# A change to a kernel

A Trainium2 kernel in raw Bass. Each change is traced through the code before it is run; then its result is given, and at the end why.

## The inputs

From the reference program:

~~~python
D_MODEL = 1024
BATCH = 1
SEQ = 512
DEPTH = 2
N_MIXERS = 2
HEAD_DIM_A = 64
DIL_GROUPS = ((128, 1), (512, 4), (2048, 16))
HEADS_PER_GROUP_A = 6
N_HEADS_A = HEADS_PER_GROUP_A * len(DIL_GROUPS)
WIDTH_A = N_HEADS_A * HEAD_DIM_A
N_BUCKETS = 32
T5_MAX_DISTANCE = 1024
N_HEADS_B = 16
QK_NOPE_DIM = 64
QK_ROPE_DIM = 32
V_HEAD_DIM = 64
Q_LORA_RANK = 256
KV_LORA_RANK = 128
WIDTH_B = N_HEADS_B * V_HEAD_DIM
IN_B = Q_LORA_RANK + KV_LORA_RANK + QK_ROPE_DIM + WIDTH_B
ROPE_THETA = 10000.0
Q_BLOCK = 128
DEPTH_A = (DEPTH + N_MIXERS - 1) // N_MIXERS
DEPTH_B = DEPTH // N_MIXERS
DEEPNORM_ALPHA = (2.0 * DEPTH) ** 0.25
DEEPNORM_BETA = (8.0 * DEPTH) ** -0.25
LN_EPS = 1e-5
RMS_EPS = 1e-6
NEG_INF = -1e30
N_META = 16
D_RNN = D_MODEL
LRU_HEADS = 16
LRU_HEAD_DIM = D_RNN // LRU_HEADS
CONV_A = 4
LRU_C = 8.0
D_CONV = D_MODEL
CONV_B = 3
N_GROUPS = 4
EXPERTS_PER_GROUP = 8
N_EXPERTS = N_GROUPS * EXPERTS_PER_GROUP
TOP_K = 2
D_EXPERT = D_MODEL // 2
BLK = 128
def setup_inputs(seed=0):
    out = dict(first_inputs(seed))
    for name, value in second_inputs(seed + 1).items():
        if name != "x":
            out[name + "_2"] = value
    return out
def setup_inputs(seed=0):
    import zlib
    import numpy as np
    out = dict(_drawn_inputs(seed))
    spreads = {}
    factors = {'c': 2.848,
     'rel_bias': 8.0,
     'ada_b': 8.0,
     'a_w_in': 4.845,
     'a_w_out': 6.33,
     'b_w_in': 2.958,
     'b_q_norm': 8.0,
     'b_w_uq': 8.0,
     'b_kv_norm': 8.0,
     'b_w_out': 2.967,
     'lru_conv_b_2': 3.353,
     'lru_b_a_2': 41.419,
     'lru_b_i_2': 21.352,
     'moe_b_group_2': 5.532,
     'moe_b_expert_2': 17.858}
    for name, (base, spread) in spreads.items():
        noise = np.random.default_rng([zlib.crc32(name.encode()), seed]).standard_normal(out[name].shape)
        drawn = base * np.exp(spread * noise) if base else spread * noise
        out[name] = __import__('jax').numpy.asarray(drawn.astype(out[name].dtype))
    for name, factor in factors.items():
        out[name] = (out[name] * factor).astype(out[name].dtype)
    return out
~~~

## The kernel

This version passes the check below. Parts that the changes do not touch are left out, as marked.

~~~python
from collections import deque
from contextlib import ExitStack
import numpy as np
import concourse.bass as bass
from concourse import mybir
F32 = mybir.dt.float32
BF16 = mybir.dt.bfloat16
I32 = mybir.dt.int32
U32 = mybir.dt.uint32
ALU = mybir.AluOpType
ACT = mybir.ActivationFunctionType
AX = mybir.AxisListType
P = 128
D = 1024
DC = D // P
S = 512
# ... lines 17 to 20 left out
HPG = 6
# ... lines 22 to 33 left out
SCALE_B = float(QW) ** -0.5
NE = 32
# ... lines 36 to 39 left out
CAP = 64
HEAVY = 7
FIXED = 2
NBS = NE + HEAVY
NPR = (NBS + 1) // 2
NOVER = 16
NBLK = NBS + NOVER
EMPTY = 1 << 12
# ... lines 48 to 65 left out
        step = dil // 4 if g == 2 else 1
# ... lines 67 to 106 left out
STREAM = plan_slabs()
TURN = {k: n for n, k in enumerate(STREAM)}
def place_slabs():
    slot, use, prev, last, ring_at = [], [], [], {}, 0
# ... lines 111 to 123 left out
        last[s] = n
# ... lines 125 to 150 left out
    after = [[order[i - 1]] if i else [] for i in range(len(order))]
# ... lines 152 to 205 left out
def build(nc, a, out):
    with ExitStack() as ctx:
        def sb(name, shape, dt=F32):
            return ctx.enter_context(nc.sbuf_tensor(name, shape, dt))
        def sem(name):
            return ctx.enter_context(nc.semaphore(name))
# ... lines 212 to 217 left out
        before = sb("before", [P, P], BF16)
# ... lines 219 to 232 left out
        slot_tok = arena[:, 24784:24784 + NBLK].bitcast(I32)
        half_id = arena[:, 24848:24848 + NBLK].bitcast(I32)
        pair_tok = arena[:, 24904:24904 + NPR].bitcast(I32)
        row_cols = arena[:, 24924:24924 + 4 * DC].rearrange("p (l i c) -> p l i c", l=2, i=2)
# ... lines 237 to 242 left out
        ps = ctx.enter_context(nc.psum_tensor("ps", [P, 8, 512], F32))
        def at(o, n):
            return arena[:, o:o + n]
        X = at(0, 5 * D).rearrange("p (t d) -> p t d", d=D)
        HT = at(6144, DC * TM).rearrange("p (c t) -> p c t", t=TM)
        R0 = 10368
        M0 = R0 + 1920
# ... lines 250 to 294 left out
        xeT = [at(M0 + 2048 + 1024 * i, 1024).rearrange("p (c t) -> p c t", t=P) for i in range(2)]
        zg = [at(M0 + 4096 + 256 * i, 256) for i in range(2)]
        hs = [at(M0 + 4608 + 256 * i, 256) for i in range(2)]
        hb = [at(M0 + 5120 + 256 * i, 256).rearrange("p (c h t) -> p h c t", c=2, h=2) for i in range(2)]
        yo = [at(M0 + 5632 + 512 * i, 512) for i in range(2)]
        yin = [at(R0 + 2 * D * i, 2 * D).rearrange("p (k d) -> p k d", k=2) for i in range(5)]
# ... lines 301 to 303 left out
        RT = M0 + 4224
# ... lines 305 to 308 left out
        ohb = at(RT + 800, 80).bitcast(BF16).rearrange("p (t n) -> p t n", n=NE)
# ... lines 310 to 320 left out
        place_i = at(25184 + 3 * NE, 20).bitcast(I32)
        rank = at(25184 + 4 * NE, NE)
        slot_of = at(M0 + 20, 10).rearrange("p (t k) -> p t k", k=2)
        place = at(M0, 10 * 2)
# ... lines 325 to 331 stand in the diff
        assign_no = at(R0 + 15160, 10)
        part_no = at(R0 + 15170, 1)
        ovf = at(RT + 1250, NOVER + 1)
        prow = at(R0, P)
# ... lines 336 to 340 left out
        meta_x = X[:, 4, :]
        squared = at(6144, D)
# ... lines 343 to 346 left out
        x1_d = dram("x1_rows", [S, D])
        h_d = [dram(f"h_rows{l}", [(TM, S)[l], D]) for l in range(2)]
        ya_d = [dram(f"assignment_rows{l}", [2 * (TM, S)[l], D]) for l in range(2)]
# ... lines 350 to 354 left out
        consts_in, numbers_set, hot_ready = sem("consts_in"), sem("numbers_set"), sem("hot_ready")
# ... lines 356 to 360 left out
        vec_own, act_own = sem("vec_own"), sem("act_own")
# ... lines 362 to 371 left out
        lnp_in, row_cols_in = sem("lnp_in"), sem("row_cols_in")
# ... lines 373 to 378 left out
        fac_in, fac_exp = sem("fac_in"), sem("fac_exp")
        s_ready, root_ready = sem("s_ready"), sem("root_ready")
        lam_a, lam_b = sem("lam_a"), sem("lam_b")
        rw_in, h_out = sem("rw_in"), sem("h_out")
# ... lines 383 to 389 stand in the diff
        yo_sent = [sem(f"yo_sent{i}") for i in range(2)]
        yin_in = [sem(f"yin_in{t}") for t in range(5)]
        alpha_done, scale_ready = sem("alpha_done"), sem("scale_ready")
# ... lines 393 to 399 left out
        def bank(name):
            return 2 * (JOB[name] % 2)
        def tokens(tile):
            return slice(0, META) if tile == 4 else slice(META + P * tile, META + P * (tile + 1))
        def rows_of(tile):
            return META if tile == 4 else P
# ... lines 406 to 425 left out
            g, b = LN0 + 8 * (k - 1) + c, LN0 + 40 + 8 * (k - 1) + c
            return cols[:, g:g + 1], cols[:, b:b + 1]
        def turned_whole(k, t):
# ... lines 429 to 434 stand in the diff
            return ps[:, 4 + 2 * (n % 2) + h, :]
        def done(eng, name):
            eng.wait_ge(proj_done, JOB[name] + 1)
# ... lines 438 to 441 left out
        def spread(ap, at_dim, n):
            dims = [list(x) for x in ap.ap]
            return bass.AP(ap.tensor, ap.offset, dims[:at_dim] + [[0, n]] + dims[at_dim:])
# ... lines 445 to 453 left out
        def load_params(eng, which):
            for name, src in which:
                eng.dma_start(prow[PROWS[name]:PROWS[name] + src.shape[0], :], src).then_inc(prow_in, 16)
        block = ctx.enter_context(nc.Block())
        def consumed(turn):
# ... lines 459 to 462 left out
            last = {
# ... lines 464 to 510 left out
        def expert_slab(turn, w):
            return shaped(turn, DC, FE) if w < 2 else shaped(turn, 2, 2 * D)
        def landed(eng, turn):
            eng.wait_ge(slab_landed[SLOT[turn]], 16 * USE[turn])
        def SENT(l, par):
            return 16 * ((NBS * (l + 1) + 1 - par) // 2)
        @block.sync
        def _(sp):
            def dense(turn):
                if PREV[turn] is not None:
                    sp.wait_ge(*consumed(PREV[turn]))
                src = source(*STREAM[turn])
                sp.dma_start(shaped(turn, src.shape[1], src.shape[2]), src).then_inc(slab_landed[SLOT[turn]], 16)
            def experts(l):
                chosen, first = {}, TURN[("expert", l, (0, 0))]
                for _, _, (at_, w) in expert_stream(l):
                    turn = TURN[("expert", l, (at_, w))]
                    if (at_, w) == (FIXED, 0):
                        sp.wait_ge(order_ready, l + 1)
                    if at_ < FIXED:
                        chosen[at_] = at_
                    elif w == 0:
                        chosen[at_] = sp.value_load(order_i[RANK[at_]:RANK[at_] + 1, 0:1], min_val=0, max_val=NE - 1)
                    if PREV[turn] is not None:
                        sp.wait_ge(*consumed(PREV[turn]))
                    if turn == first + RING:
                        sp.wait_ge(*((yT_ready, DC) if l == 0 else (comb_done, COMBINED[(3, 3)] + 1)))
                    if turn == first + RING + 1:
# ... lines 539 to 545 stand in the diff
                        dense(turn)
                o, base = ov[l], first + RING - 1
                sp.wait_ge(y_ready, NBS * (l + 1))
                sp.wait_ge(route_ready, l + 1)
                n_over = sp.value_load(over_i[0:1, NOVER:NOVER + 1], min_val=0, max_val=NOVER)
                with sp.If(n_over > 0):
                    for j in range(NOVER):
                        with sp.If(n_over > j):
                            if j:
                                sp.wait_ge(o["y"], j)
                            e = sp.value_load(over_i[0:1, j:j + 1], min_val=0, max_val=NE - 1)
                            for w in range(3):
                                sp.dma_start(expert_slab(base + w, w), expert_source(l, e, w)).then_inc(o["w"], 16)
                            sp.wait_ge(o["out"], 16 * (j + 1))
                        with sp.Else():
                            sp.nop()
                with sp.Else():
                    sp.nop()
                for par in range(2):
                    sp.wait_ge(yo_sent[par], SENT(l, par))
                for t in ((4, 0, 1, 2, 3), range(NT))[l]:
                    r = rows_of(t)
                    sp.dma_start(yin[t][0:r], ya_d[l][2 * P * t:2 * P * t + 2 * r, :].rearrange("(p k) d -> p k d", k=2))\
                      .then_inc(yin_in[t], 16)
            load_params(sp, PARAMS[:5])
# ... lines 571 to 573 left out
            sp.dma_start(x_first, a["x"][0].rearrange("(t p) d -> p t d", p=P)).then_inc(x_in, 16)
# ... lines 575 to 577 left out
            for t in range(5):
                sp.wait_ge(yin_in[t], 16)
# ... lines 580 to 583 left out
        def _(pe):
            count = [0]
            def begin(name, ahead=0):
                n = count[0] + ahead
                assert JOBS[n] == name, (JOBS[n], name)
                if n >= 2:
                    pe.wait_ge(proj_free[n % 2], n // 2)
                return ps[:, 2 * (n % 2), :], ps[:, 2 * (n % 2) + 1, :]
# ... lines 592 to 598 left out
            def turn_tile(k, t):
                n = TURNED[(k, t)]
                r = rows_of(t)
                src = x_first if k == 0 else X
# ... lines 603 to 905 left out
            def scores_b(u):
                h, t = unit_b(u)
                U = NUA + u
# ... lines 909 to 920 left out
            def pv_b(u, ks):
                h, t = unit_b(u)
                U = NUA + u
# ... lines 924 to 981 left out
            parts_c = [(shaped(turns[k // 4], 4, D), k % 4) for k in range(DC)]
            meta_banks = begin("metaC")
# ... lines 984 to 989 left out
            def meta_out():
                taken(pe, "metaC")
                pe.wait_ge(fold_meta_set, 1)
                b0, b1 = begin("outC_4")
                pe.matmul(b0[0:META, :], fold_meta, meta_parts[:, 0:512], start=True, stop=True).then_inc(half_out, 1)
                end(pe.matmul(b1[0:META, :], fold_meta, meta_parts[:, 512:D], start=True, stop=True))
# ... lines 996 to 1004 left out
            def route(l):
                tiles = range(5 if l == 0 else 4)
                pe.wait_ge(onehot_ready, l + 1)
                b0, _ = begin(f"ranks{l}")
# ... lines 1009 to 1019 stand in the diff
                    r = rows_of(i // 2)
                    pe.wait_ge(hot_ready, (0, 10)[l] + i + 1)
                    ins = pe.matmul(b0[:, 0:NBLK], row_hot[0:r, i, :], block_hot[0:r, i, :], start=False, stop=i == n - 1)
                end(ins)
            def turn_rows(rows, n):
                for c in range(DC):
                    o = P * (c % 4)
                    ins = pe.transpose(ps[:, c // 4, o:o + n], rows[0:n, c:D:DC], ident[0:n, 0:n])
                return ins
            def wide(w, j, rows_t, bank_):
                for k in range(DC):
                    for i in range(2):
                        ins = pe.matmul(ps[CAP * i:CAP * (i + 1), bank_, 256 * j:256 * (j + 1)], rows_t[:, k, :],
                                        w[:, k, 256 * i:256 * (i + 1)], start=k == 0, stop=k == DC - 1)
                return ins
            def turn_hidden(src, bank_):
                for c in range(2):
                    ins = pe.transpose(ps[:, bank_, P * c:P * (c + 1)], src[:, c:256:2], ident[:])
                return ins
            def down(w, hidden, bank_):
                for k in range(FC):
                    for i in range(2):
                        o = D * (k % 2) + 512 * i
                        ins = pe.matmul(ps[CAP * i:CAP * (i + 1), bank_, :], hidden[:, k // 2, k % 2, :], w[:, k // 2, o:o + 512],
                                        start=k == 0, stop=k == FC - 1)
# ... lines 1045 to 1051 stand in the diff
            def block_in(l, n):
                B = NBS * l + n
                tg, tu = (TURN[("expert", l, (BLOCKS[n][0], w))] for w in range(2))
# ... lines 1055 to 1066 stand in the diff
                B = NBS * l + n
                if B >= 2:
                    pe.wait_ge(hb_ready, B - 1)
                pe.wait_ge(hs_ready, B + 1)
                turn_hidden(hs[B % 2], 4 + B % 2).then_inc(tg_ready, 1)
            def block_out(l, n):
                B = NBS * l + n
# ... lines 1074 to 1079 left out
            def over_blocks(l):
# ... lines 1081 to 1083 left out
                with pe.If(n_over > 0):
                    for j in range(NOVER):
                        with pe.If(n_over > j):
                            pe.wait_ge(o["x"], 16 * (j + 1))
                            turn_rows(xe[0], CAP).then_inc(o["xt"], 1)
                            pe.wait_ge(o["xc"], DC * (j + 1))
                            pe.wait_ge(o["w"], 48 * (j + 1))
                            wide(expert_slab(base, 0), 0, xeT[0][:, :, 0:CAP], 2)
                            wide(expert_slab(base + 1, 1), 1, xeT[0][:, :, 0:CAP], 2).then_inc(o["g"], 1)
# ... lines 1093 to 1097 left out
                        with pe.Else():
                            pe.nop()
                with pe.Else():
                    pe.nop()
# ... lines 1102 to 1111 stand in the diff
                    block_turn(l, n)
                    if n % 2 and n + 3 < NBS:
                        turn_pair(l, (n + 3) // 2)
                block_out(l, NBS - 1)
                pe.wait_ge(yo_ready, NBS * (l + 1))
# ... lines 1117 to 1158 left out
        def job_bank(name, n=512):
            return ps[:, bank(name), 0:n]
# ... lines 1161 to 1169 left out
        def _(act):
            own = [0]
            def mark(ins):
                own[0] += 1
                ins.then_inc(act_own, 1)
            def settle():
                act.wait_ge(act_own, own[0])
            def free(ins, name):
                ins.then_inc(proj_free[JOB[name] % 2], 1)
# ... lines 1179 to 1187 left out
            act.activation(csilu[:, 0, :], cols[:, PROWS["c"]:PROWS["c"] + DC], ACT.Tanh, scale=0.5).then_inc(lam_a, 1)
# ... lines 1189 to 1192 left out
            def turn_copy(k, t):
                n = TURNED[(k, t)]
                r = rows_of(t)
                for h in range(2 if turned_whole(k, t) else 1):
                    act.wait_ge(turned, 2 * n + 1 + h)
                    src = turn_bank(n, h)
                    for c in range(4):
                        scale, bias = turn_scales(k, t, 4 * h + c)
# ... lines 1201 to 1263 left out
            def qkv_out(g, i):
# ... lines 1265 to 1268 left out
                if i < 6:
                    dst = (q_g if i < 3 else k_g)[g][:, i % 3, :]
                    src = job_bank(name)
                    if g:
                        dst, src = tiles4(dst), by_residue(src)
# ... lines 1274 to 1276 left out
            def silu_tanh(name, dst, n=512):
                done(act, name)
                act.activation(dst, job_bank(name, n), ACT.Tanh, scale=0.5).then_inc(silu_ready, 1)
            def pt_copy(U, pT):
# ... lines 1281 to 1284 left out
                act.activation(pT[U % 4][:, 0:w], ps[:, (6, 1)[U % 2], 0:w], ACT.Copy).then_inc(pt_copied, 1)
            for i in range(10):
                qkv_out(0, i)
            for u in range(NUA + 1):
                if u < NUA:
                    g, h, n = UNITS_A[u]
                    act.wait_ge(max_ready, u + 1)
                    sp = scores_sb[u % 3]
# ... lines 1293 to 1318 left out
            for c in range(3):
                done(act, f"lat_{c}")
                act.activation(sgB[:, c, :], job_bank(f"lat_{c}"), ACT.Square).then_inc(lat_sq, 1)
# ... lines 1322 to 1359 left out
            for u in range(NUB + 2):
                if u < NUB:
                    U = NUA + u
                    act.wait_ge(max_ready, U + 1)
                    act.wait_ge(pt_ready, U - 2)
                    act.activation(scores_sb[U % 3], ps[:, 4 + U % 2, :], ACT.Exp, bias=nmax[:, 4 + U % 4:5 + U % 4],
                                   scale=SCALE_B, accum_out=dsum[:, U % 4:U % 4 + 1]).then_inc(scores_read, 1)
# ... lines 1367 to 1377 left out
            def lru_decay(c):
                if c >= 2:
                    act.wait_ge(yT_ready, c - 1)
                for name, dst, hbias in ((f"ra_{c}", sT, 0), (f"ri_{c}", gx, 1)):
                    done(act, name)
                    free(act.activation(halves(dst[:, c % 2, :]), job_pair(name, 264), ACT.Tanh, scale=0.5,
                                        bias=half_b[:, hbias, c:c + 1]), name)
                taken(act, f"ra_{c}")
                mark(act.activation(root[:, c % 2, :], sT[:, c % 2, :], ACT.Tanh, scale=lamc[:, 0, c:c + 1], bias=lamc[:, 0, c:c + 1]))
                settle()
                act.activation(sT[:, c % 2, :], sT[:, c % 2, :], ACT.Exp, scale=lamc[:, 1, c:c + 1], bias=lamc[:, 1, c:c + 1])\
                   .then_inc(s_ready, 1)
                act.activation(root[:, c % 2, :], root[:, c % 2, :], ACT.Sqrt, scale=-1.0).then_inc(root_ready, 1)
            for c in range(DC):
# ... lines 1392 to 1396 left out
                act.activation(tB, tB, ACT.Tanh, scale=GELU_C).then_inc(gelu_th, 1)
# ... lines 1398 to 1400 left out
                free(act.activation(halves(upad[:, 3:TM + 3]), job_pair(f"ux_{c}", 264), ACT.Copy), f"ux_{c}")
                if c:
                    lru_decay(c - 1)
            lru_decay(7)
            done(act, "metaC")
            free(act.activation(halves(meta_parts), job_pair("metaC"), ACT.Copy), "metaC")
# ... lines 1407 to 1420 stand in the diff
                act.wait_ge(gu_ready, B + 1)
                if B >= 2:
                    act.wait_ge(hs_ready, B - 1)
                act.activation(zg[B % 2], ps[:, 2 + B % 2, 0:256], ACT.Tanh, scale=0.5).then_inc(tanh_ready, 1)
            def yo_copy(B):
                act.wait_ge(y_ready, B + 1)
                if B >= 2:
# ... lines 1428 to 1437 stand in the diff
                    n = B - NBS * l
                    if n % 2 and n + 3 < NBS:
                        xet_copy(l, (n + 3) // 2)
                yo_copy(NBS * (l + 1) - 1)
# ... lines 1442 to 1444 left out
                with act.If(n_over > 0):
                    for j in range(NOVER):
                        with act.If(n_over > j):
                            act.wait_ge(o["xt"], j + 1)
                            for c in range(DC):
                                act.activation(xeT[0][:, c, 0:CAP], turned_pair(CAP)[:, c, :], ACT.Identity,
                                               scale=row_cols[:, l, 0, c:c + 1], bias=row_cols[:, l, 1, c:c + 1]).then_inc(o["xc"], 1)
                            act.wait_ge(o["g"], j + 1)
                            act.activation(zg[0], ps[:, 2, 0:256], ACT.Tanh, scale=0.5).then_inc(o["t"], 1)
# ... lines 1454 to 1458 left out
                            act.activation(yo[0], ps[:, 6, :], ACT.Copy).then_inc(o["yo"], 1)
# ... lines 1460 to 1463 left out
            def route(l):
                act.wait_ge(pg_in, l + 1)
                nt = 5 if l == 0 else 4
                mark(act.activation(adr[:, 0:nt, 0:NG], adr[:, 0:nt, 0:NG], ACT.Exp))
                act.activation(sm[:, 5, 0:nt], sm[:, 4, 0:nt], ACT.Exp).then_inc(pg_exp, 1)
# ... lines 1469 to 1484 left out
        def _(vec):
            own = [0]
            def mark(ins):
                own[0] += 1
                ins.then_inc(vec_own, 1)
            def settle():
                vec.wait_ge(vec_own, own[0])
            def step(ins):
                mark(ins)
                settle()
            def free(ins, name):
                ins.then_inc(proj_free[JOB[name] % 2], 1)
# ... lines 1497 to 1530 left out
            def turn_copy(k, t):
# ... lines 1532 to 1536 left out
                src = turn_bank(n, 1)
                for c in range(4):
                    scale, bias = turn_scales(k, t, 4 + c)
# ... lines 1540 to 1617 left out
            def mod_copy(i):
                vec.wait_ge(mod_row, i + 1)
                vec.tensor_copy(mod_rows[i], job_bank(f"mod0_{FIRST_MODS[i]}")).then_inc(mod_sum, 1)
# ... lines 1621 to 1647 left out
            def scores_max_a(u):
# ... lines 1649 to 1654 left out
                b, sp = ps[:, 4 + u % 2, :], scores_sb[u % 3]
                if g == 0:
# ... lines 1657 to 1662 left out
                    vec.tensor_reduce(negm[:, 0, n, h:h + 1], sp[:, 0:w], AX.X, ALU.max, negate=True).then_inc(max_ready, 1)
                else:
# ... lines 1665 to 1667 left out
                    vec.tensor_reduce(negm[:, g, :, h], tiles4(sp), AX.X, ALU.max, negate=True).then_inc(max_ready, 1)
            def o_copy_a(pair):
                vec.wait_ge(pv_done, O_LAST[pair] + 1)
                g = pair // 3
                src, dst = ps[:, (7, 3)[pair % 2], :], oT_a[:, pair, :]
                if g:
                    src, dst = tiles4(src), by_residue(dst)
                vec.tensor_copy(dst, src).then_inc(o_copied, 1)
# ... lines 1676 to 1678 left out
            def rows_copy(name):
                g = int(name[-1])
                done(vec, name)
                src, d = job_bank(name)[0:HPG, :], (rows_m if name[0] == "n" else rows_d)[0:HPG, g, :]
                if g:
                    src, d = tiles4(src), by_residue(d)
# ... lines 1685 to 1727 left out
            vec.tensor_tensor(m_, spread(t_, 1, 3), m_, ALU.subtract).then_inc(fac_in, 1)
# ... lines 1729 to 1734 left out
            vec.tensor_tensor(m_, m_, spread(s_, 1, 3), ALU.mult).then_inc(factors_ready, 1)
# ... lines 1736 to 1802 left out
            vec.tensor_reduce(fold4, ident[:].rearrange("p (g m) -> p m g", m=ROPE), AX.X, ALU.add).then_inc(fold4_set, 1)
# ... lines 1804 to 1869 left out
            vec.tensor_reduce(fold_meta, ident[:].rearrange("p (g m) -> p m g", m=32)[:, 0:META, :], AX.X, ALU.add).then_inc(fold_meta_set, 1)
# ... lines 1871 to 1880 left out
            for c in range(DC):
# ... lines 1882 to 1887 left out
                free(vec.scalar_tensor_tensor(halves(yT[:, c, :]), halves(tB), 1.0, job_pair(name, 264), ALU.add, ALU.mult), name)
# ... lines 1889 to 1902 left out
            def route(l):
                nt = 5 if l == 0 else 4
                mark(vec.tensor_tensor(adr[:, 0:nt, 0:NG], lg[:, 0:nt, 0:NG], spread(g8[:, 0:nt, 0], 2, NG), ALU.subtract))
                settle()
                vec.tensor_tensor(sm[:, 4, 0:nt], e8[:, 0:nt, 1], e8[:, 0:nt, 0], ALU.subtract).then_inc(pg_in, 1)
                name = f"ranks{l}"
                done(vec, name)
# ... lines 1910 to 1915 stand in the diff
                settle()
                mark(vec.tensor_tensor(key_col[0:NE], key[0:NE], ident[0:NE, 0:NE], ALU.mult))
                mark(vec.tensor_scalar(need_i, need_i, 6, None, ALU.arith_shift_right))
                settle()
                mark(vec.tensor_reduce(cnt[0:NE, 1, 0:1], key_col[0:NE], AX.X, ALU.add))
# ... lines 1921 to 1924 left out
                free(vec.tensor_copy(rank, job_bank(f"order{l}", NE)), f"order{l}")
                taken(vec, f"order{l}")
                vec.wait_ge(numbers_set, 9)
                mark(vec.tensor_scalar(heavy, rank, float(HEAVY), None, ALU.is_lt))
                mark(vec.scalar_tensor_tensor(base_of, rank, float(HEAVY), rank, ALU.min, ALU.add))
                mark(vec.scalar_tensor_tensor(key[0:NE], rank[0:NE], part_no[0:NE], expert_of[0:NE], ALU.is_equal, ALU.mult))
                settle()
                mark(vec.tensor_tensor(need, need, heavy, ALU.subtract))
                mark(vec.tensor_scalar(full, heavy, float(CAP), float(CAP), ALU.mult, ALU.add))
                mark(vec.tensor_reduce(cnt[0:NE, 0, 0:1], key[0:NE], AX.X, ALU.add))
                mark(vec.scalar_tensor_tensor(over_at, heavy, float(1 - NBS), base_of, ALU.add, ALU.add))
                mark(vec.scalar_tensor_tensor(A, spread(base_of, 1, nt), float(CAP), c, ALU.mult, ALU.add))
# ... lines 1937 to 1940 left out
                free(vec.tensor_tensor(T_, c, spread(full, 1, nt), ALU.is_ge), name)
# ... lines 1942 to 1945 left out
                step(vec.scalar_tensor_tensor(T_, T_, float(CAP), spread(over_at, 1, nt), ALU.mult, ALU.mult))
                step(vec.tensor_tensor(A, A, T_, ALU.add))
                step(vec.tensor_tensor(picked[:, :, 0:nt, :], oh[:, :, 0:nt, :], spread(A, 1, 2), ALU.mult))
                step(vec.tensor_reduce(slot_of[:, 0:nt, :].rearrange("p t k -> p k t"), picked[:, :, 0:nt, :], AX.X, ALU.add))
                slots = slot_of.rearrange("p t k -> p (t k)")
                step(vec.tensor_copy(slot_i[:, 0:2 * nt], slots[:, 0:2 * nt]))
                mark(vec.tensor_scalar(place_i[:, 0:2 * nt], slot_i[:, 0:2 * nt], CAP - 1, None, ALU.bitwise_and))
                mark(vec.tensor_scalar(place_i[:, 10:10 + 2 * nt], slot_i[:, 0:2 * nt], 6, None, ALU.arith_shift_right))
                settle()
                step(vec.tensor_copy(place, place_i))
                for i in range(2 * nt):
                    mark(vec.tensor_scalar(row_hot[:, i, :], column_no, place[:, i:i + 1], None, ALU.is_equal))
                    vec.tensor_scalar(block_hot[:, i, :], block_no, place[:, 10 + i:11 + i], assign_no[:, i:i + 1],
                                      ALU.is_equal, ALU.mult).then_inc(hot_ready, 1)
                vec.wait_ge(pg_exp, l + 1)
                step(vec.tensor_reduce(sm[:, 6, 0:nt], adr[:, 0:nt, 0:NG], AX.X, ALU.add))
                step(vec.scalar_tensor_tensor(sm[:, 7, 0:nt], sm[:, 5, 0:nt], 1.0, sm[:, 6, 0:nt], ALU.add, ALU.mult))
                step(vec.reciprocal(gates[:, 0, 0:nt], sm[:, 7, 0:nt]))
# ... lines 1964 to 1974 stand in the diff
                step(vec.tensor_tensor(ovt, spread(cnt[0:1, 2, :], 1, NOVER), spread(expert_of[0:1, 0:NOVER], 2, NE), ALU.is_le))
                mark(vec.tensor_copy(ovf[0:1, NOVER:NOVER + 1], cnt[0:1, 2, NE - 1:NE]))
                step(vec.tensor_reduce(ovf[0:1, 0:NOVER], ovt, AX.X, ALU.add))
                step(vec.tensor_scalar(ovf[0:1, 0:NOVER], ovf[0:1, 0:NOVER], float(NE - 1), None, ALU.min))
                vec.tensor_copy(over_i[0:1, :], ovf[0:1, :]).then_inc(route_ready, 1)
            def turned_hidden(bank_):
                return ps[:, bank_, 0:256].rearrange("p (c h t) -> p h c t", c=2, h=2)
            def hidden(B):
                vec.wait_ge(tanh_ready, B + 1)
                z, b = zg[B % 2], 2 + B % 2
                vec.scalar_tensor_tensor(z, z, 1.0, ps[:, b, 0:256], ALU.add, ALU.mult).then_inc(zg_ready, 1)
# ... lines 1986 to 1988 left out
                vec.scalar_tensor_tensor(hs[B % 2], z, 0.5, ps[:, b, 256:512], ALU.mult, ALU.mult).then_inc(hs_ready, 1)
            def hidden_copy(B):
                if B >= 2:
                    vec.wait_ge(y_ready, B - 1)
# ... lines 1993 to 2000 stand in the diff
                    if 1 <= n < 5:
                        alpha(l, n - 1)
                    if l == 0 and n == LENT_BACK + 3:
# ... lines 2004 to 2007 left out
                vec.wait_ge(y_ready, NBS * (l + 1))
                with vec.If(n_over > 0):
                    for j in range(NOVER):
                        with vec.If(n_over > j):
                            vec.wait_ge(o["t"], j + 1)
                            vec.scalar_tensor_tensor(zg[0], zg[0], 1.0, ps[:, 2, 0:256], ALU.add, ALU.mult).then_inc(o["z"], 1)
                            vec.wait_ge(o["z"], j + 1)
                            vec.scalar_tensor_tensor(hs[0], zg[0], 0.5, ps[:, 2, 256:512], ALU.mult, ALU.mult).then_inc(o["hs"], 1)
# ... lines 2016 to 2021 left out
            def alpha(l, t):
                r, x = rows_of(t), X[0:rows_of(t), t, :]
                vec.wait_ge(h_out, 16 * (5 if l == 0 else 9))
# ... lines 2025 to 2038 stand in the diff
                x, y = X[0:r, t, :], yin[t][0:r]
                vec.wait_ge(alpha_done, 5 if l == 0 else 9)
                vec.wait_ge(yin_in[t], 16 * (l + 1))
# ... lines 2042 to 2052 left out
            def summed(t):
                o = 32 * (LN[(5, t)] % 2)
                vec.wait_ge(squares_ready, t + 1)
                vec.tensor_scalar(spec[:, o + 14:o + 15], spec[:, o + 2:o + 3], 1.0 / D, LN_EPS, ALU.mult, ALU.add).then_inc(var_ready, 1)
# ... lines 2057 to 2096 left out
        def _(pool):
            own = [0]
            def mark(ins):
                own[0] += 1
                ins.then_inc(pool_own, 1)
# ... lines 2102 to 2136 left out
            def load_lnp(l):
                for i in range(2):
                    v = LNP[l][i]
                    pool.dma_start(lnp[:, i, :], bass.AP(v.tensor, v.offset, [[0, P], [1, D]])).then_inc(lnp_in, 16)
# ... lines 2141 to 2153 left out
            pool.dma_start(X[:, 0:NT, :], a["x"][0].rearrange("(t p) d -> p t d", p=P)).then_inc(x_back, 16)
            pool.wait_ge(factors_ready, 1)
            pool.wait_ge(lnp_in, 32)
            for t in range(NT):
                affine(0, t)
                pool.dma_start(x1_d[P * t:P * (t + 1), :], X[:, t, :]).then_inc(x1_out, 16)
# ... lines 2160 to 2170 left out
            pool.dma_start(X[:, 0:NT, :], x1_d.rearrange("(t p) d -> p t d", p=P)).then_inc(x1_back, 16)
# ... lines 2172 to 2190 left out
            pool.iota(column_no, pattern=[[0, 2], [1, CAP]], base=0, channel_multiplier=0, allow_small_or_imprecise_dtypes=True)\
                .then_inc(numbers_set, 1)
            fives = block_no[:, FIXED:FIXED + 5 * HEAVY].rearrange("p (g j) -> p g j", j=5)
            lights = NE - FIXED - HEAVY
            for at_, pattern, first in ((block_no[:, 0:FIXED], [[1, FIXED]], NBS - FIXED),
# ... lines 2196 to 2199 left out
                pool.iota(at_, pattern=pattern, base=first, channel_multiplier=0, allow_small_or_imprecise_dtypes=True)\
                    .then_inc(numbers_set, 1)
            pool.iota(assign_no, pattern=[[2 * P, 5], [1, 2]], base=-EMPTY, channel_multiplier=2, allow_small_or_imprecise_dtypes=True)\
                .then_inc(numbers_set, 1)
            pool.memset(empty_row, float(EMPTY)).then_inc(numbers_set, 1)
            pool.iota(part_no, pattern=[[0, 1]], base=0, channel_multiplier=1, allow_small_or_imprecise_dtypes=True)\
                .then_inc(numbers_set, 1)
            for l in range(2):
                for i, v in enumerate((a["ln_g_2"][l, 0], a["ln_b_2"][l, 0])):
                    pool.dma_start(row_cols[:, l, i, :], v.rearrange("(p c) -> p c", c=DC)).then_inc(row_cols_in, 16)
# ... lines 2210 to 2214 left out
            def rows_out(l, t):
                r0 = P * t
                pool.wait_ge(normed, 2 * LN[(2 + 2 * l, t)] + 2)
                pool.dma_start(h_d[l][r0:r0 + rows_of(t), :], X[0:rows_of(t), t, :]).then_inc(h_out, 16)
# ... lines 2219 to 2226 left out
            def gather(l, j):
                J, n = NPR * l + j, pair_rows(j)
                if J >= 2:
                    pool.wait_ge(xt_done, J - 1)
                gather_rows(l, pair_tok[0:n, j:j + 1], xe[J % 2][0:n]).then_inc(xe_landed[J % 2], 16)
            def scatter(l, n):
                B = NBS * l + n
                pool.wait_ge(yo_ready, B + 1)
                scatter_rows(l, n, yo[B % 2]).then_inc(yo_sent[B % 2], 16)
# ... lines 2236 to 2243 stand in the diff
                for n in range(NBS):
                    scatter(l, n)
                    if n % 2 and (n + 7) // 2 < NPR:
                        gather(l, (n + 7) // 2)
                    if l == 0 and n == LENT_BACK:
                        pool.wait_ge(*consumed(max(t for t in range(len(STREAM)) if SLOT[t] == LENT and STREAM[t][1] == 0)))
                        pool.dma_start(X[0:META, 4, :], h_d[0][S:TM, :]).then_inc(meta_back, 16)
                    if l == 1 and n == NBS - 2:
# ... lines 2252 to 2258 left out
                with pool.If(n_over > 0):
                    for j in range(NOVER):
                        with pool.If(n_over > j):
                            gather_rows(l, slot_tok[0:CAP, NBS + j:NBS + j + 1], xe[0][0:CAP]).then_inc(o["x"], 16)
                            pool.wait_ge(o["yo"], j + 1)
                            scatter_rows(l, NBS + j, yo[0]).then_inc(o["out"], 16)
# ... lines 2265 to 2316 left out
~~~

## The check

Each version is built for the chip and then run in the instruction-level simulator with its race detector on. The run must end, and the outputs must be finite and agree with the reference within bounds. A version can fail by a data race, a semaphore race, a deadlock, NaN or inf, wrong values, a read of memory that it has not written, or a refusal by the build. The simulator fills memory that was never written with NaN and refuses most reads of bytes that still belong to an earlier tile.

## Change 1, to the kernel above

~~~diff
--- before.py
+++ after.py
@@ -325,7 +325,9 @@
         picked = at(M0 + 32, 2 * 5 * NE).rearrange("p (k t n) -> p k t n", k=2, n=NE)
         emptied = at(M0 + 6400, NBLK)
         row_hot = at(M0 + 576, 10 * P).rearrange("p (i r) -> p i r", r=P)
-        block_hot = at(M0 + 1856, 10 * NBLK).rearrange("p (i b) -> p i b", b=NBLK)
+        chosen_rows = at(6144, 10 * CAP).rearrange("p (i j) -> p i j", j=CAP)
+        chosen_at = at(M0 + 352, 10).rearrange("p (t e) -> p t e", e=FIXED)
+        block_hot = at(M0 + 3072, 10 * NBLK).rearrange("p (i b) -> p i b", b=NBLK)
         ovt = at(M0 + 5632, NOVER * NE)[0:1].rearrange("p (j e) -> p j e", e=NE)
         column_no = at(R0 + 14976, P)
         block_no = at(R0 + 15104, NBLK)
@@ -383,7 +385,8 @@
         pg_in, pg_exp, onehot_ready, tok_ready = (sem(n) for n in ("pg_in", "pg_exp", "onehot_ready", "tok_ready"))
         order_ready, above_ready = sem("order_ready"), sem("above_ready")
         xe_landed = [sem(f"xe_landed{i}") for i in range(2)]
-        xt_done, xet_copied, xet_half = sem("xt_done"), sem("xet_copied"), sem("xet_half")
+        xt_done, xet_copied = sem("xt_done"), sem("xet_copied")
+        chosen_ready, chunk_chosen = sem("chosen_ready"), sem("chunk_chosen")
         gu_ready, tanh_ready, hs_ready, tg_ready, hb_ready, y_ready, yo_ready = (
             sem(n) for n in ("gu_ready", "tanh_ready", "hs_ready", "tg_ready", "hb_ready", "y_ready", "yo_ready"))
         zg_ready, gate_done = sem("zg_ready"), sem("gate_done")
@@ -429,6 +432,10 @@
             return k == 4 and t != 3
         def pair_rows(j):
             return P if 2 * j + 1 < NBS else CAP
+        def gathered(J):
+            return J // 2 + 1 - (J // NPR + 1) * (J % 2 == 0)
+        def chosen_pair(c):
+            return ps[:, 4 + c // 2, P * (c % 2):P * (c % 2 + 1)]
         def turned_pair(n):
             return ps[:, 0:2, :].rearrange("p b (c t) -> p (b c) t", t=P)[:, :, 0:n]
         def turn_bank(n, h):
@@ -539,7 +546,7 @@
                         done(sp, f"router{l}_3")
                     if turn == first + RING + 2:
                         sp.wait_ge(h_out, 16 * (5 if l == 0 else 9))
-                        sp.wait_ge(xe_landed[NPR * l % 2], 16 * (NPR * l // 2 + 1))
+                        sp.wait_ge(xt_done, NPR * l + 1)
                     sp.dma_start(expert_slab(turn, w), expert_source(l, chosen[at_], w)).then_inc(slab_landed[SLOT[turn]], 16)
                 if l == 0:
                     for turn in range(first + 3 * NE, first + 3 * NE + 2):
@@ -1009,11 +1016,23 @@
                 for t in tiles:
                     product(b0[:, NE * t:NE * (t + 1)], [(before[:], ohb[:, t, :])] + [(ones_h[:], ohb[:, s, :]) for s in range(t)])
                 end(product(b0[:, 160:192], [(ones_h[:], ohb[:, s, :]) for s in tiles]))
+                def chosen(c):
+                    for t in tiles:
+                        r = rows_of(t)
+                        ins = pe.matmul(chosen_pair(c), X[0:r, t, c:D:DC], chosen_rows[0:r, FIXED * t:FIXED * (t + 1), :],
+                                        start=t == 0, stop=t == tiles[-1])
+                    if c % 2:
+                        ins.then_inc(chunk_chosen if c < DC - 1 else xt_done, 1)
+                pe.wait_ge(chosen_ready, l + 1)
+                chosen(0)
                 pe.wait_ge(above_ready, l + 1)
                 b0, _ = begin(f"order{l}")
                 end(product(b0[:, 0:NE], [(ones_h[0:NE, :], above[0:NE, :])]))
-                b0, _ = begin(f"table{l}")
-                n = 2 * len(tiles)
+                for c in range(1, DC):
+                    chosen(c)
+            def table(l):
+                _, b0 = begin(f"table{l}")
+                n = 2 * (5 if l == 0 else 4)
                 pe.wait_ge(numbers_set, 9)
                 pe.matmul(b0[:, 0:NBLK], ones[0:1, :], empty_row, start=True, stop=False)
                 for i in range(n):
@@ -1045,7 +1064,7 @@
                 return ins
             def turn_pair(l, j):
                 J = NPR * l + j
-                pe.wait_ge(xe_landed[J % 2], 16 * (J // 2 + 1))
+                pe.wait_ge(xe_landed[J % 2], 16 * gathered(J))
                 if J:
                     pe.wait_ge(xet_copied, J)
                 turn_rows(xe[J % 2], pair_rows(j)).then_inc(xt_done, 1)
@@ -1055,12 +1074,12 @@
                 J = NPR * l + n // 2
                 rows_t = xeT[J % 2][:, :, CAP * (n % 2):CAP * (n % 2 + 1)]
                 pe.wait_ge(xet_copied, J + 1)
-                if n == 0:
-                    pe.wait_ge(xet_half, l + 1)
                 if B >= 2:
                     pe.wait_ge(hs_ready, B - 1)
                 landed(pe, tg)
                 wide(expert_slab(tg, 0), 0, rows_t, 2 + B % 2).then_inc(gate_done, 1)
+                if n == 0:
+                    table(l)
                 landed(pe, tu)
                 wide(expert_slab(tu, 1), 1, rows_t, 2 + B % 2).then_inc(gu_ready, 1)
             def block_turn(l, n):
@@ -1102,10 +1121,9 @@
             def experts(l):
                 pe.wait_ge(proj_free[0], (count[0] + 1) // 2)
                 pe.wait_ge(proj_free[1], count[0] // 2)
-                turn_pair(l, 0)
                 for n in range(NBS):
                     block_in(l, n)
-                    if n == 0:
+                    if n == 1:
                         turn_pair(l, 1)
                     if n:
                         block_out(l, n - 1)
@@ -1407,14 +1425,17 @@
             normed_and_turned(3, 2, ORDER_C, lag=1)
             def xet_copy(l, j):
                 J, n = NPR * l + j, pair_rows(j)
-                act.wait_ge(xt_done, J + 1)
+                if j:
+                    act.wait_ge(xt_done, J + 1)
                 if J >= 2:
                     act.wait_ge(gu_ready, NBS * l + max(0, 2 * j - 2))
-                last = DC // 2 if j == 0 else DC
-                for c in range(last):
-                    ins = act.activation(xeT[J % 2][:, c, 0:n], turned_pair(n)[:, c, :], ACT.Identity, scale=row_cols[:, l, 0, c:c + 1],
+                for c in range(DC):
+                    if j == 0:
+                        act.wait_ge(*((chunk_chosen, 3 * l + c // 2 + 1) if c < DC - 2 else (xt_done, J + 1)))
+                    src = turned_pair(n)[:, c, :] if j else chosen_pair(c)
+                    ins = act.activation(xeT[J % 2][:, c, 0:n], src, ACT.Identity, scale=row_cols[:, l, 0, c:c + 1],
                                          bias=row_cols[:, l, 1, c:c + 1])
-                    if c < last - 1:
+                    if c < DC - 1:
                         mark(ins)
                 ins.then_inc(xet_copied, 1)
             def gate_tanh(B):
@@ -1428,10 +1449,11 @@
                     act.wait_ge(yo_sent[B % 2], 16 * (B // 2))
                 act.activation(yo[B % 2], ps[:, 6 + B % 2, :], ACT.Copy).then_inc(yo_ready, 1)
             def experts(l):
+                act.wait_ge(row_cols_in, 64)
                 xet_copy(l, 0)
                 for B in range(NBS * l, NBS * (l + 1)):
                     gate_tanh(B)
-                    if B == NBS * l:
+                    if B == NBS * l + 1:
                         xet_copy(l, 1)
                     if B > NBS * l:
                         yo_copy(B - 1)
@@ -1910,6 +1932,11 @@
                 b = job_bank(name)
                 c = b[:, 0:NE * nt].rearrange("p (t n) -> p t n", n=NE)
                 load = b[:, 160:192]
+                vec.wait_ge(numbers_set, 9)
+                step(vec.scalar_tensor_tensor(chosen_at[:, 0:nt, :], ohb[:, 0:nt, 0:FIXED], -float(EMPTY), c[:, :, 0:FIXED], ALU.mult, ALU.add))
+                vec.scalar_tensor_tensor(chosen_rows[:, 0:FIXED * nt, :], spread(column_no[:, 0:CAP], 1, FIXED * nt), -float(EMPTY),
+                                         spread(chosen_at[:, 0:nt, :].rearrange("p t e -> p (t e)"), 2, CAP), ALU.add, ALU.is_equal)\
+                   .then_inc(chosen_ready, 1)
                 A, T_ = elm[:, 0:nt, :], tq[:, 0:nt, :]
                 mark(vec.scalar_tensor_tensor(key, load, 64.0, key_bias[:], ALU.mult, ALU.add))
                 mark(vec.tensor_scalar(need_i, load, float(CAP - 1), None, ALU.add))
@@ -1964,11 +1991,12 @@
                 mark(vec.tensor_tensor(gates[:, 1, 0:nt], gates[:, 0, 0:nt], sm[:, 5, 0:nt], ALU.mult))
                 name = f"table{l}"
                 done(vec, name)
-                step(vec.tensor_copy(slot_tok, job_bank(name, NBLK)))
+                by_slot = ps[:, bank(name) + 1, 0:NBLK]
+                step(vec.tensor_copy(slot_tok, by_slot))
                 lo, hi = slice(0, CAP), slice(CAP, P)
                 vec.tensor_scalar(pair_tok[lo], slot_tok[lo, 0:NBS:2], 1, None, ALU.arith_shift_right).then_inc(tok_ready, 1)
                 vec.tensor_scalar(pair_tok[hi, 0:NBS // 2], slot_tok[hi, 1:NBS:2], 1, None, ALU.arith_shift_right).then_inc(tok_ready, 1)
-                free(vec.tensor_copy(emptied, job_bank(name, NBLK)), name)
+                free(vec.tensor_copy(emptied, by_slot), name)
                 taken(vec, name)
                 vec.tensor_scalar(half_id, emptied, 2.0, upper[:, 0:1], ALU.mult, ALU.add).then_inc(tok_ready, 1)
                 vec.tensor_scalar(slot_tok[lo, NBS:NBLK], slot_tok[lo, NBS:NBLK], 1, None, ALU.arith_shift_right).then_inc(tok_ready, 1)
@@ -1993,8 +2021,6 @@
                 vec.wait_ge(tg_ready, B + 1)
                 vec.tensor_copy(hb[B % 2], turned_hidden(4 + B % 2)).then_inc(hb_ready, 1)
             def experts(l):
-                vec.wait_ge(row_cols_in, 64)
-                first_rows(l)
                 for n in range(NBS):
                     hidden(NBS * l + n)
                     hidden_copy(NBS * l + n)
@@ -2025,14 +2051,6 @@
                 vec.wait_ge(lnp_in, 32 * (3 + 2 * l))
                 step(vec.scalar_tensor_tensor(x, x, ALPHA, lnp[0:r, 0, :], ALU.mult, ALU.mult))
                 vec.scalar_tensor_tensor(x, lnp[0:r, 1, :], ALPHA, x, ALU.mult, ALU.add).then_inc(alpha_done, 1)
-            def first_rows(l):
-                vec.wait_ge(xt_done, NPR * l + 1)
-                for c in range(DC // 2, DC):
-                    ins = vec.tensor_scalar(xeT[NPR * l % 2][:, c, :], turned_pair(P)[:, c, :], row_cols[:, l, 0, c:c + 1],
-                                            row_cols[:, l, 1, c:c + 1], ALU.mult, ALU.add)
-                    if c < DC - 1:
-                        mark(ins)
-                ins.then_inc(xet_half, 1)
             def combine(l, t, between=None):
                 n = COMBINED[(3 + 2 * l, t)]
                 r = rows_of(t)
@@ -2236,8 +2254,7 @@
             def experts(l):
                 pool.wait_ge(h_out, 16 * (5 if l == 0 else 9))
                 pool.wait_ge(tok_ready, 4 * l + 2)
-                for j in range(2):
-                    gather(l, j)
+                gather(l, 1)
                 pool.wait_ge(tok_ready, 4 * l + 4)
                 gather(l, 2)
                 gather(l, 3)
~~~

### Trace

1. The hunks, in order.
- New SBUF views `chosen_rows` (6144..6783) and `chosen_at` (M0+352, 10 words); `block_hot` moves from M0+1856 to M0+3072.
- `xet_half` goes; `chosen_ready` and `chunk_chosen` come in.
- Helpers `gathered(J)` and `chosen_pair(c)` (PSUM bank 4+c//2, columns 128·(c%2)).
- SP: the wait at `first + RING + 2` becomes `xt_done >= NPR*l+1`.
- PE `route`: eight `chosen(c)` groups, with `order` between c=0 and c=1; `table` becomes a function on the job's second bank.
- PE `turn_pair` waits for `16*gathered(J)`.
- PE `block_in`: `xet_half` wait removed, `table(l)` called at n=0.
- PE `experts`: `turn_pair(l,0)` removed, `turn_pair(l,1)` moves to n=1.
- ACT `xet_copy`: j=0 reads banks 4–7 in chunks; `experts` gains `row_cols_in` and delays `xet_copy(l,1)`.
- DVE `route`: writes `chosen_at`, `chosen_rows`; reads the table from `bank+1`.
- DVE: `first_rows` and its waits removed.
- Pool: `gather(l,0)` removed.

2. Constants. NBS=39, NPR=20, NBLK=55, R0=10368, M0=12288. `xeT[0]` is M0+2048..3071, `xeT[1]` M0+3072..4095. `block_hot` is 550 words, M0+3072..3621, inside `xeT[1]`. `chosen_at` at M0+352..361 starts just after `picked` (M0+32+320). `chosen_rows` lies over `HT` and `squared`.

3. Does `gathered` match the gathers? Each layer gathers j=1..19: ten odd, nine even. J=1: 0+1−0=1. J=2: 2−1=1. J=18: 10−1=9. J=19: 10. J=21: 11. J=22: 12−2=10. J=38: 20−2=18. J=39: 20. These equal the running counts per parity. `xt_done` still gains 20 per layer (one from `chosen(7)`, 19 from `turn_pair`). `chunk_chosen` gains three per layer (c=1,3,5), matching `3*l + c//2 + 1`. The counts close.

4. Values of the selection. `chosen_at = −4096·ohb + c`; the test is `column_no − 4096 == chosen_at`, true only where `ohb`=1 and the column equals the rank c. The integers are exact in fp32. Slots that no token takes become zero columns. Ranks of 64 and above match nothing and belong to the overflow path. `block_no[:, 0:FIXED]` is 37, 38, with `NBS - FIXED` as base; the mapping of block n to slot column lies in omitted lines.

5. Accumulation groups in a shared bank. `chosen(0)` and `chosen(1)` share bank 4. The Trainium skill, "PSUM — Partial Sum Buffer", states that a start flag clears written-bits over the bank but leaves data. `chosen(0)` finishes all tiles before `chosen(1)` starts, so its sums stay. ACT reads bank 4+c//2 only after the odd chunk's increment, and PE then writes the next bank, so readers and writer are in different banks.

6. Who used banks 4–7 before `chosen(0)`? `turn_bank` gives banks 4–7, read by `turn_copy` on ACT and DVE. `chosen(0)` waits `chosen_ready`, after `done(vec, "ranks")`, which follows `onehot_ready` and the router jobs that consume `HT`, the output of those copies. The same chain puts the router's `HT` reads before DVE's write of `chosen_rows`. The router lines themselves are left out.

7. Later PE writes to banks 4–7. `block_in(l,0)` waits `xet_copied >= J+1`, carried by ACT's c=7 copy; the other seven carry `mark`. The earlier code had the same shape of signal, but the closing fact is that ACT's queue is strict FIFO by the PSUM page cited above, and `block_turn` and `down` come after that wait. This closes.

8. Is there a wait cycle? ACT's `xet_copy(l,0)` comes after its `route`, which waits `pg_in`, given by DVE before `done(vec, ranks)`. PE `experts` opens with `proj_free[0] >= (count+1)//2` and `proj_free[1] >= count//2`; `count` no longer includes `table`, so it needs only `ranks` and `order` freed. DVE frees `ranks` at the `T_` line, before `done(vec, table)`. `table` needs `hot_ready`, also earlier on DVE. Pool's `gather(l,1)` needs `tok_ready`, given after `table`. DVE reaches `hidden(B0)` after `route` ends, and PE first needs the `hs_ready` of B0 in `block_turn(l,0)`, after `table`. Pool's `gather(l,3)` waits `xt_done >= J−1`, from `turn_pair(l,1)`, which follows `block_in(l,1)` and needs no scatter. No cycle forms.

9. Which bank does `table` write? `ranks`, `order` and `table` are begun in that order, so `table` has the parity of `ranks`. With even parity it takes bank 1; with odd parity bank 3. `wide` for B=0 and B=39 writes banks 2 and 3. With bank 3, `block_in(0,1)` would write bank 3 with no printed wait for DVE's `by_slot` reads, and in layer 1 block 39's gate half would share the bank with the table. The job parity is in omitted lines. With bank 1, `turn_pair(l,1)` overwrites banks 0–1 after `xe_landed[1]`, behind `tok_ready >= 4l+2`. That count covers the two `pair_tok` ops, which follow `step(tensor_copy(slot_tok, by_slot))`. The second read, `tensor_copy(emptied, by_slot)`, is issued after both increments.

10. Is the `emptied` read ordered before `turn_rows` writes bank 1? The chain through `gather(l,1)` stops at `tok_ready` 2, which precedes that read. The opening `proj_free` waits used to cover the `table` job and no longer do. The move of `turn_pair(l,1)` to n=1 supplies another path: in the loop it follows `block_turn(l,0)`, which has `pe.wait_ge(hs_ready, B + 1)`. DVE increments `hs_ready` in `hidden(B0)`, after `taken(vec, name)` in `route`, which stands right after `free(vec.tensor_copy(emptied, by_slot), name)`. The body of `taken` is left out; its place matches a wait on the free count. The order holds through that line.

11. `block_hot` against `xeT[1]`. In layer 0 ACT first writes `xeT[1]` in `xet_copy(0,1)`, after `xt_done >= 2` from `turn_pair(0,1)`, later on PE than `table`'s reads. In layer 1, J=20 uses `xeT[0]`, clear of `block_hot` and of `row_hot` (M0+576..1855). The old place at M0+1856..2405 overlapped `xeT[0]`, which the move avoids. The places of `xe[0]` and `xe[1]` are left out; their gathers wait on `tok_ready`, after `table` ends.

12. `X` as a new PE operand. `chosen` reads `X` in fp32 from SBUF with stride 8, the slices `turn_rows` uses, output 128 columns. DVE's `alpha` overwrites `X` after `hidden`, which follows `gu_ready` and so `xt_done`. SP's slab at `RING + 2` now waits for `xt_done` from `chosen(7)`, covering both `X` and `chosen_rows`. The slab at `RING + 1` has `done(sp, router_3)` as its own added wait, which freed `HT` before. `chosen_rows` now lives at the start of `HT`, written and read after the router. If that slot starts at 6144 the slab DMA is unordered with it; `X` ends at 5120, `HT` spans 6144..10367, and the slot addresses are left out.

13. Removed waits. `row_cols_in` moves to ACT, the only reader of `row_cols` left. `numbers_set` is added before DVE's read of `column_no`.

14. Weighing. No printed line gives a certain fault. Two possible races rest on omitted lines: the `RING + 1` slab over `chosen_rows`, and odd job parity for `table`. The riskiest printed access is `turn_pair(l,1)` writing bank 1 after the `emptied` read, closed by `pe.wait_ge(hs_ready, B + 1)` in `block_turn(l,0)`. The forecast is a pass, with a data race the next most likely outcome.

Verdict before the run: it passes the check (chance of passing: 57 in 100).

### Result

The version passed the check. It also gave the right result on a Trainium2 chip.

## Why change 1 passed

A near version failed with a data race:

~~~text
PsumBankConflict: PSUM bank conflict (core 0): Activation READ(ps) and the earlier PE WRITE(ps) both use PSUM bank 6, partitions 0-31, and nothing orders them: the earlier instruction is PE instruction #2243 and engine Activation is only synchronized with PE instructions through #2233.
Prior Instruction I-5300 :  PE Matmult out=[dt.float32@ps_set+3328:[[4096, 128], [1, 128]]] in=[dt.float32@arena_set+6528:[[25600, 128], [1, 128]], dt.float32@arena_set+3074:[[25600, 128], [8, 128]]] start_tensor_calc=False stop_tensor_calc=False tile_size=(128, 128) tile_position=(0, 0) 
[cut]
~~~

From that version to this one:

~~~diff
--- before.py
+++ after.py
@@ -436,5 +436,5 @@
             return J // 2 + 1 - (J // NPR + 1) * (J % 2 == 0)
         def chosen_pair(c):
-            return ps[:, 6 + c // 4, P * (c % 4):P * (c % 4 + 1)]
+            return ps[:, 4 + c // 2, P * (c % 2):P * (c % 2 + 1)]
         def turned_pair(n):
             return ps[:, 0:2, :].rearrange("p b (c t) -> p (b c) t", t=P)[:, :, 0:n]
@@ -1022,5 +1022,6 @@
                         ins = pe.matmul(chosen_pair(c), X[0:r, t, c:D:DC], chosen_rows[0:r, FIXED * t:FIXED * (t + 1), :],
                                         start=t == 0, stop=t == tiles[-1])
-                    ins.then_inc(chunk_chosen if c < DC - 1 else xt_done, 1)
+                    if c % 2:
+                        ins.then_inc(chunk_chosen if c < DC - 1 else xt_done, 1)
                 pe.wait_ge(chosen_ready, l + 1)
                 chosen(0)
@@ -1431,5 +1432,5 @@
                 for c in range(DC):
                     if j == 0:
-                        act.wait_ge(*((chunk_chosen, (DC - 1) * l + c + 1) if c < DC - 1 else (xt_done, J + 1)))
+                        act.wait_ge(*((chunk_chosen, 3 * l + c // 2 + 1) if c < DC - 2 else (xt_done, J + 1)))
                     src = turned_pair(n)[:, c, :] if j else chosen_pair(c)
                     ins = act.activation(xeT[J % 2][:, c, 0:n], src, ACT.Identity, scale=row_cols[:, l, 0, c:c + 1],
~~~

The new `chosen(c)` groups let PE keep writing PSUM while ACT already copies finished chunks into `xeT`. That overlap is the easiest place to break. The Trainium skill, "PSUM — Partial Sum Buffer", states the rule: two engines must not touch one bank × quadrant at once, even on disjoint columns, so the guard goes by bank.

The near version packed four chunks per bank, `ps[:, 6 + c // 4, P * (c % 4):...]`, and signalled after each chunk. ACT could read chunk c while PE wrote a later chunk into the same bank. The message agrees with the rule: ACT reads bank 6, synchronized through #2233, against PE write #2243. Its offset 3328 is 6·512 + 256, chunk 2, and its `X` operand 3074 is 3·1024 + 2, tile 3. Chunk 1's last matmul is #2239, later than #2233, so ACT had not waited for chunk 1. Ten back, counting the one `order` matmul between `chosen(0)` and `chosen(1)`, is chunk 0's last matmul. The read is therefore chunk 0's copy, whose wait covers no write of chunks 1 and 2.

The passing version puts two chunks per bank, `ps[:, 4 + c // 2, ...]`, and increments only under `if c % 2:`, after the bank's last matmul. ACT waits `chunk_chosen >= 3 * l + c // 2 + 1`, or `xt_done` for bank 7, so each bank is complete before it is read, and PE has moved to the next.

The trace in hindsight. Step 5 decided it: ACT reads bank 4+c//2 only after the odd chunk's increment, exactly what the near version lacked. Step 3's counts recount correctly.

Step 9 is false in one clause: it finds no printed wait between DVE's `by_slot` reads and `block_in(0,1)`, but on PE `block_in(l,1)` follows `block_turn(l,0)`, whose `pe.wait_ge(hs_ready, B + 1)` is the wait that step 10 relies on. Step 14 therefore counts a race in layer 0 from odd parity that this line rules out; what odd parity would break is layer 1, where `table` would overwrite block 39's gate columns.

Steps 4, 6, 9, 11 and 12 rested on left-out lines; step 10 guessed the body of `taken`, though `hs_ready` also follows the `emptied` read on DVE's queue. The pass with the race detector on settles, for this run, the two open doubts: no race arose from `table`'s bank parity (step 9) or from the `RING + 1` slab over `chosen_rows` (step 12). The chip run gave the right result.

To carry over. When a change lets one engine read matmul results chunk by chunk while PE still writes later chunks, check that each increment follows the last PE write to that PSUM bank, not merely to the columns being read.
